# A change to a kernel

A Trainium2 kernel in raw Bass. Each change is traced through the code before it is run; then its result is given, and at the end why.

## The inputs

From the reference program:

~~~python
D_MODEL = 1024
BATCH = 1
SEQ = 256
DEPTH = 2
GRID_W = 64
HEAD_DIM = 128
ATTN_WIDTH = D_MODEL
N_HEADS = ATTN_WIDTH // HEAD_DIM
N_KV_HEADS = 2
GROUP = N_HEADS // N_KV_HEADS
KV_WIDTH = N_KV_HEADS * HEAD_DIM
Q_BLOCK = 128
ROPE_THETA = 10000.0
ROPE_HALF = HEAD_DIM // 2
POOL_WINDOWS = (2, 4, 8, 16)
N_POOL_GROUPS = 4
POOL_WIDTH = D_MODEL // 2
POOL_GROUP_DIM = POOL_WIDTH // N_POOL_GROUPS
IN_COLS = ATTN_WIDTH + 2 * KV_WIDTH + POOL_WIDTH + 2 * D_MODEL
N_PEER_HEADS = 8
PEER_QUERY_DIM = 512
SUBKEY_DIM = PEER_QUERY_DIM // 2
N_KEYS = 128
N_EXPERTS = N_KEYS * N_KEYS
PEER_TOPK = 16
TOKEN_BLOCK = 128
N_ADA = 6
EPS = 1e-6
DEPTH_2 = 4
N_MIXERS = 3
HEAD_DIM_2 = 64
ROT_DIM = HEAD_DIM_2 // 4
ROPE_THETA_2 = 500000.0
NORM_EPS = 1e-6
D_FF = 4 * D_MODEL
DIFF_HEADS = D_MODEL // (2 * HEAD_DIM_2)
DIFF_QK_WIDTH = DIFF_HEADS * 2 * HEAD_DIM_2
DIFF_V_DIM = 2 * HEAD_DIM_2
DIFF_IN = 2 * DIFF_QK_WIDTH + DIFF_HEADS * DIFF_V_DIM
DENSE_Q_BLOCK = 128
MOBA_TOPK = 3
def setup_inputs(seed=0):
    out = dict(first_inputs(seed))
    for name, value in second_inputs(seed + 1).items():
        if name != "x":
            out[name + "_2"] = value
    return out
def setup_inputs(seed=0):
    import zlib
    import numpy as np
    out = dict(_drawn_inputs(seed))
    spreads = {}
    factors = {'q_norm_w': 8.0,
     'k_norm_w': 8.0,
     'pool_scale': 2.972,
     'mlp_norm_g_2': 3.204,
     'diff_lam_q2_2': 4.059,
     'diff_subln_g_2': 3.852,
     'swa_b_in_2': 25.668,
     'swa_sinks_2': 18.377,
     'final_norm_g_2': 7.86}
    for name, (base, spread) in spreads.items():
        noise = np.random.default_rng([zlib.crc32(name.encode()), seed]).standard_normal(out[name].shape)
        drawn = base * np.exp(spread * noise) if base else spread * noise
        out[name] = __import__('jax').numpy.asarray(drawn.astype(out[name].dtype))
    for name, factor in factors.items():
        out[name] = (out[name] * factor).astype(out[name].dtype)
    return out
~~~

## The kernel

This version passes the check below. Parts that the changes do not touch are left out, as marked.

~~~python
from contextlib import ExitStack
import concourse.bass as bass
import numpy as np
from concourse import mybir
F32 = mybir.dt.float32
F32R = mybir.dt.float32r
I32 = mybir.dt.int32
U32 = mybir.dt.uint32
ALU = mybir.AluOpType
ACT = mybir.ActivationFunctionType
AX = mybir.AxisListType.X
P = 128
D = 1024
S = 256
NT = S // P
KC = D // P
UC = 512
RING = 4
# ... lines 19 to 41 left out
IN_UNITS = [(n * UC, UC) for n in range(6)]
# ... lines 43 to 112 left out
class Counts:
    def __init__(self, ring=RING):
        self.ring = ring
        self.unit = 0
        self.lin = 0
# ... lines 118 to 125 left out
        self.slot = [0] * ring
    def next_slot(self):
        s = self.unit % self.ring
# ... lines 129 to 147 left out
NCH = len(CHUNKS)
# ... lines 149 to 159 left out
INS1 = ["x", "c", "ada_w", "ada_b", "norm_mix_w", "w_in", "q_norm_w", "k_norm_w", "w_attn_o",
# ... lines 161 to 166 left out
def program(nc, T, out):
    with ExitStack() as ctx:
        def sb(name, shape, dt=F32):
            return ctx.enter_context(nc.sbuf_tensor(name, shape, dt))
        def sem(name):
            return ctx.enter_context(nc.semaphore(name))
# ... lines 173 to 187 left out
        ring = sb("ring", [P, RING, KC, UC])
# ... lines 189 to 194 left out
        cact = sb("cact", [P, KC])
# ... lines 196 to 198 left out
        sm = sb("sm", [P, 2, NT, S])
        pr = sb("pr", [P, 2, NT, S])
        pT = sb("pT", [P, 2, NT, S])
# ... lines 202 to 223 left out
        lin = ctx.enter_context(nc.psum_tensor("lin", [P, 4, 512], F32))
        psT = ctx.enter_context(nc.psum_tensor("psT", [P, 2, 512], F32))
        psS = ctx.enter_context(nc.psum_tensor("psS", [P, 2, 512], F32))
# ... lines 227 to 229 left out
        mT = pT[:, :, :, :].rearrange("p a b s -> p (a b) s")
        mixT = xn[:, 0, :].rearrange("p (g s) -> p g s", s=S)
        qTx = sm[:, :, :, :].rearrange("p a b s -> p (a b) s")
        skT = [pT[:, 0, :, :].rearrange("p a (b k) -> p (a b) k", k=NKEY),
# ... lines 234 to 236 left out
        skn = ring[:, 2, 0:2, :].rearrange("p j (q d) -> p j q d", q=2)
# ... lines 238 to 241 left out
        small = pT[:, 1, :, :].rearrange("p a s -> p (a s)")
# ... lines 243 to 245 left out
        ring3 = ring[:, 3, :, :].rearrange("p k n -> p (k n)")
        ring2 = ring[:, 2, 2:8, :].rearrange("p k n -> p (k n)")
        pr1 = pr[:, :, :, :].rearrange("p a b s -> p (a b s)")
        sm1 = sm[:, 1, :, :].rearrange("p t s -> p (t s)")
# ... lines 250 to 253 left out
        one_col = tops[:, 0, 0:1]
# ... lines 255 to 258 left out
        def tr_bank(b):
            return (psT, psS)[b // 4 % 2][:, b // 2 % 2, :]
        def gqa_bank(b):
            return {8: psT[:, 0, :], 0: psT[:, 1, :], 2: psT[:, 0, :], 4: psT[:, 1, :], 6: psS[:, 1, :]}[b]
        def swa_bank(b):
            return {8: psS[:, 1, :], 0: psT[:, 0, :], 2: psT[:, 1, :], 4: lin[:, 2, :], 6: lin[:, 3, :]}[b]
# ... lines 265 to 273 left out
        def query_slot(h):
            return (h - 1) % 2
        def query_weights(h):
            return ring[:, query_slot(h), :, :] if h else query0
        def idx_at(cb):
            return psS[:, 0, 32 * (cb % 2):32 * (cb % 2) + TOPK]
        def w_at(cb):
            return psS[:, 0, 32 * (cb % 2) + 16:32 * (cb % 2) + 32]
        mixw = sm[:, 0, :, :].rearrange("p t s -> p (t s)").rearrange("p (g n) -> p g n", g=NPG)
        ones = prow[:, :]
        late_at = [proj[:, b % 2, (b // 2) * 2 * UC:(b // 2 + 1) * 2 * UC].rearrange("p (k n) -> p k n", n=UC) for b in range(4)]
        late_at += [cst("pool")[:, b * 2 * UC:(b + 1) * 2 * UC].rearrange("p (k n) -> p k n", n=UC) for b in range(2)]
        mix_sums = modc[:, 0:4 * NMIX]
        mix_acc = [cst("causal"), cst("band"), pr[:, 0, :, :].rearrange("p a b -> p (a b)"), rope_t[:, :, :].rearrange("p a n -> p (a n)")[:, UC:2 * UC]]
        ada_acc = rope_t[:, :, :].rearrange("p (a b) n -> p a (b n)", a=2)
        sc2 = xn[:, :, :].rearrange("p t (b n) -> p (t b) n", n=256)
        bias_row = vbuf[:, 0:2, :].rearrange("p a d -> p (a d)")
        def split_tensor(name, shape, at):
            return nc.alloc_sbuf_tensor_at(name, shape, F32R, offset=at)
        ws = split_tensor("weights_split", [P, NPC, 2, D], ring_at + 2 * 4 * KC * UC)
        xh = split_tensor("xT_high", [P, KC, S], xT_at)
        xl = split_tensor("xT_low", [P, KC, S], vbuf_at + 2 * 4 * D)
        xl1 = split_tensor("first_xT_low", [P, KC, S], tokb_at)
        a_s = split_tensor("act_split", [P, 2, 2, 4 * S], proj_at)
        def raw_unit(slot):
            if slot < 2:
                return ring[:, slot, :, :].rearrange("p k n -> p (k n)")
            return vbuf[:, 4 * slot - 8:4 * slot - 4, :].rearrange("p b d -> p (b d)")
        def xT_full(g):
            buf = (pr, pT)[g // 2][:, :, :, :].rearrange("p a b s -> p (a b) s")
            return buf[:, 2 * (g % 2):2 * (g % 2) + 2, :]
        def square_scrap(i):
            if i < 8:
                return xn[:, 1, i * P:(i + 1) * P]
            return pr1[:, (i - 8) * P:(i - 7) * P] if i < 16 else sm1[:, (i - 16) * P:(i - 15) * P]
        def rl(b):
            return proj[:, 1, b * 1024:(b + 1) * 1024]
        def raw_piece(slot, p, kind, w):
            if kind == "block":
                return ring[:, slot, :, p * P:(p + 1) * P]
            return ring[:, slot, :, :].rearrange("p k n -> p (k n)")[:, p * w:(p + 1) * w]
        def part(p, which, kind, w):
            a = ws[:, p, which, 0:w]
            return a.rearrange("p (k n) -> p k n", k=KC) if kind == "block" else a
        s_const = sem("const_loaded")
        s_tables = sem("tables_loaded")
        s_c = sem("c_loaded")
        s_wide = sem("wide_params_loaded")
# ... lines 322 to 327 stand in the diff
        mix_done = sem("next_mix_sum_done")
        gates_read = sem("second_gate_rows_read")
        q0_ld = sem("first_query_weights_loaded")
        q_ld = [sem(f"query_slot_loaded{i}") for i in range(2)]
        s_pool = sem("pool_windows_loaded_again")
        s_masks = sem("masks_loaded")
        s_par = sem("params_loaded")
        s_poolw = sem("pool_weights_loaded")
        ld = [sem(f"ring_slot_loaded{i}") for i in range(RING)]
        x_ready = sem("x_ready")
        n_sq = sem("norm_squares")
        n_rec = sem("norm_reciprocal")
        n_rstd = sem("norm_rstd")
        xn_ready = sem("xn_ready")
        tr_done = sem("transposed")
        tr_used = sem("transposes_copied")
        lin_done = sem("linear_done")
        lin_used = sem("linear_copied")
        p_tr = sem("params_transposed")
        p_col = sem("params_in_columns")
        s_cact = sem("c_activated")
        s_ada = sem("ada_done")
        acc_ready = sem("ada_partial_sums_ready")
        qk_ready = sem("qk_ready")
        hn_sq = sem("head_norm_mean_ready")
        hn_rs = sem("head_norm_rstd_ready")
        sc_done = sem("scores_done")
        sc_used = sem("scores_copied")
        sm_max = sem("score_max_ready")
        ex_done = sem("exp_done")
        pn_done = sem("probs_ready")
        pt_copied = sem("probs_transposed_copied")
        pt_done = sem("probs_transposed")
        pv_done = sem("heads_done")
        pv_used = sem("heads_copied")
        pl_mm = sem("pool_matmuls")
        pl_cp = sem("pool_copied")
        tok_ready = sem("attention_rows_ready")
        merged_ready = sem("merged_ready")
        x0_ready = sem("first_tile_x_ready")
        rec0_ready = sem("first_tile_reciprocal")
        rstd0_ready = sem("first_tile_rstd")
        ps0_done = sem("first_tile_scores_done")
        ps0_used = sem("first_tile_scores_copied")
        sk_ld = [sem(f"sub_keys_loaded{i}") for i in range(2)]
        sk_done = sem("sub_keys_transposed")
        sk_used = sem("sub_keys_copied")
        q_done = sem("peer_query_done")
# ... lines 376 to 443 left out
        def _(sp):
            def unit(u, src, *free):
                slot, _ = UNIT_AT[u]
                if free:
                    sp.wait_ge(*free)
                    if free[0] is lo_ready:
                        sp.wait_ge(lo3_ready, free[1] // 3)
                sp.dma_start((raw_unit(slot) if u[0] == "in" or u in FIRST_ADA else ring[:, slot, :, :].rearrange("p k n -> p (k n)"))
                             .rearrange("p (k n) -> p k n", k=KC), src).then_inc(ld[slot], 16)
            def cols_of(w, lo, n):
                return w.rearrange("(k p) n -> p k n", p=P)[:, :, lo:lo + n]
            sp.dma_start(cact[:, :], T["c"].rearrange("a (k p) -> p (a k)", p=P)).then_inc(s_c, 16)
            def params(l):
                sp.dma_start(prow[0:48, :], T["ada_b"][l].rearrange("(r j) -> r j", j=P)).then_inc(s_par, 16)
                sp.dma_start(prow[48:56, :], T["norm_mix_w"][l].rearrange("(r j) -> r j", j=P)).then_inc(s_par, 16)
                sp.dma_start(prow[56:64, :], T["norm_ffn_w"][l].rearrange("(r j) -> r j", j=P)).then_inc(s_par, 16)
                sp.dma_start(prow[64:72, :], T["c"].rearrange("a (r j) -> (a r) j", j=P)).then_inc(s_par, 16)
                sp.dma_start(prow[72:76, :], T["pool_scale"][l].rearrange("(r j) -> r j", j=P)).then_inc(s_par, 16)
            for n in range(NMIX):
                sp.dma_start(ring[:, n, :, :], cols_of(T["ada_w"][0], n * UC, UC)).then_inc(pre_ld[n], 16)
                if n == 1:
                    params(0)
                if n == 2:
                    sp.dma_start(x[:, :, :], T["x"][0].rearrange("(t p) d -> p t d", p=P)).then_inc(s_const, 16)
                    sp.dma_start(const[:, 0:P], T["consts"][:, 0:P]).then_inc(s_const, 16)
            sp.wait_ge(pre_acc, 1)
            def first_unit(w):
                for p in range(NPC):
                    sp.dma_start(ring[:, 0, 2 * p:2 * p + 2, :], cols_of(w, 0, UC)[:, 2 * p:2 * p + 2, :]).then_inc(in0_ld[p], 16)
            first_unit(T["w_in"][0])
            sp.dma_start(const[:, P:CRES], T["consts"][:, P:CRES]).then_inc(s_tables, 16)
            sp.dma_start(posi[:, :], T["positions_2"].rearrange("a (t p) -> p (a t)", p=P)).then_inc(s_rows, 16)
            sp.dma_start(sinks[:, :], T["swa_sinks_2"].to_broadcast([P, 16])).then_inc(s_rows, 16)
            sp.dma_start(rows2[0:32, :], T["attn_norm_g_2"].rearrange("l (r j) -> (l r) j", j=P)).then_inc(s_rows, 16)
            sp.dma_start(rows2[32:64, :], T["mlp_norm_g_2"].rearrange("l (r j) -> (l r) j", j=P)).then_inc(s_rows, 16)
            for slot in range(2):
                sp.dma_start(rows2[64 + 8 * slot:72 + 8 * slot, :], T["diff_subln_g_2"][slot:slot + 1, :].to_broadcast([8, P])).then_inc(s_rows, 16)
            for l in range(DEPTH):
                def w_in(n, *free):
                    unit(("in", n), cols_of(T["w_in"][l], n * UC, UC), *free)
                def ada(n, *free):
                    unit(("ada", n), cols_of(T["ada_w"][l], n * UC, UC), *free)
                def split(n):
                    return lo_ready, 3 * (n + 1)
                def summed(n):
                    return acc_ready, SUM_AT["ada", n] + 1
                if l:
                    sp.wait_ge(last_sum, l)
                ada(4)
# ... lines 493 to 499 stand in the diff
                for g in range(2):
                    lo = (3 * g + 2) * D
                    sp.dma_start(rowb[:, g, :], T["ada_b"][l][lo:lo + D].rearrange("(a d) -> a d", a=1).to_broadcast([P, D])).then_inc(s_wide, 16)
                w_in(2, *split(0))
                ada(6, *summed(4))
                w_in(3, *split(1))
                ada(7, *summed(5))
                if l:
                    sp.dma_start(cst("pool"), T["consts"][:, COFF["pool"][0]:COFF["pool"][1]]).then_inc(s_pool, 16)
                w_in(4, *split(2))
                w_in(5, *split(3))
                ada(8, *summed(6))
                w_in(6, *split(4))
                ada(9, *summed(7))
                w_in(7, *split(5))
                unit(("o", 0), cols_of(T["w_attn_o"][l], 0, UC), *split(6))
                unit(("o", 1), cols_of(T["w_attn_o"][l], UC, UC), *split(7))
                sp.wait_ge(*summed(8))
                sp.dma_start(poolw, T["w_pool_o"][l].rearrange("(k p) n -> p k n", p=P)).then_inc(s_poolw, 16)
                unit(("w", 0), cols_of(T["w_out"][l], 0, UC), lin_done, 8)
                unit(("w", 1), cols_of(T["w_out"][l], UC, UC))
                def query_load(h):
                    sp.dma_start(query_weights(h), cols_of(T["w_query"][l], h * UC, UC)).then_inc(q_ld[query_slot(h)] if h else q0_ld, 16)
                def keys_load(h):
                    sp.dma_start((pr if h < 2 else skn)[:, h % 2, :, :], T["sub_keys"][l][h].rearrange("q n d -> n q d")).then_inc(sk_ld[h % 2], 16)
                def late_quarters(*quarters):
                    for j in quarters if l + 1 < DEPTH else [j for j in quarters if j < 8]:
                        if LATE_BEFORE[j] is not None:
                            sp.wait_ge(late_read, LATE_BEFORE[j] + 1)
                        n, k = j // 4, 2 * (j % 4)
                        src = cols_of(T["ada_w"][l], (10 + n) * UC, UC) if n < 2 else cols_of(T["ada_w"][l + 1], (n - 2) * UC, UC)
                        sp.dma_start(late_at[LATE_BUF[j]], src[:, k:k + 2, :]).then_inc(late_ld[LATE_BUF[j]], 16)
                sp.wait_ge(tr_used, 4 + 5)
                late_quarters(0, 1)
                sp.wait_ge(pv_done, GQA.nout)
                late_quarters(2, 3, 4, 5)
                keys_load(0)
                late_quarters(6, 7)
                query_load(0)
                keys_load(1)
                late_quarters(*range(8, 16), 22, 23, 16, 17)
                sp.wait_ge(s_ada, SUM_AT["ada", 11] + 1)
                sp.dma_start(m8[:, :], T["consts"][:, CRES:CW]).then_inc(s_m8, 16)
                late_quarters(18, 19, 20, 21)
                sp.wait_ge(lin_done, 8 + 7)
                query_load(1)
                sp.wait_ge(lin_done, 8 + 10)
                query_load(2)
# ... lines 548 to 567 left out
                first_unit(T["w_in"][l + 1] if l + 1 < DEPTH else T["diff_w_in_2"][0])
# ... lines 569 to 574 left out
            for i, m in enumerate(MIXERS2):
# ... lines 576 to 581 left out
                w_in, w_o, units = {0: (T["diff_w_in_2"], T["diff_w_out_2"], IN_UNITS),
                                    1: (T["moba_w_in_2"], T["moba_w_out_2"], IN_UNITS),
                                    2: (T["swa_w_in_2"], T["swa_w_out_2"], SWA_UNITS)}[i % 3]
                def unit2(src, kc=KC, cols=UC):
# ... lines 586 to 588 left out
                    dst = ring[:, slot, :, :].rearrange("p k n -> p (k n)")[:, 0:kc * cols]
                    sp.dma_start(dst.rearrange("p (k n) -> p k n", k=kc), src).then_inc(ld[slot], 16)
                for n, (lo, cols) in enumerate(units):
# ... lines 592 to 594 left out
                    unit2(cols_of(w_in[slot], lo, cols), cols=cols)
# ... lines 596 to 606 left out
                with sp.Fori(0, 3) as r:
                    for k, src in enumerate((down[2 * r], up[2 * r + 2], down[2 * r + 1], up[2 * r + 3])):
                        wait_loop(sp, lo_ready, 16 * r + NPC * (u0 + k - RING2 + 1))
                        at = (u0 + k) % RING2
                        dst = ring[:, at, :, :].rearrange("p k n -> p (k n)")
# ... lines 612 to 620 left out
        def _(pe):
# ... lines 622 to 676 left out
            def three(out_ap, lhs, rhs, first, last):
                pe.matmul(out_ap, lhs[0], rhs[0], start=first, stop=False, skip_group_check=True)
                pe.matmul(out_ap, lhs[1], rhs[0], start=False, stop=False, skip_group_check=True)
                return pe.matmul(out_ap, lhs[0], rhs[1], start=False, stop=last, skip_group_check=True)
# ... lines 681 to 704 left out
            def attention(C, m, v_piece=None, late=None, v_at=DENSE_AT, early=None):
# ... lines 706 to 708 left out
                for i in range(m.nsub + 4):
# ... lines 710 to 713 left out
                    if i < m.nsub:
                        g = C.sc + i
                        qb, kb, lo, hi = m.score_operands(i)
                        if g >= 2:
                            pe.wait_ge(sc_used, g - 1)
                        for t in range(NT):
                            n = m.keys(t)
                            mm = pe.matmul(psS[:, g % 2, t * S:t * S + n], qkT[lo:hi, qb, t * P:(t + 1) * P],
                                           qkT[lo:hi, kb, 0:n], start=True, stop=True)
                        mm.then_inc(sc_done, 1)
                    o = m.head_at(i, 2)
                    if o is not None:
                        g = C.out + o
                        pe.wait_ge(*((ex_done, C.sc + o + 1) if m.join == 1 else (pn_done, C.pn + o + 1)))
                        if g >= 2:
                            pe.wait_ge(pt_copied, g - 1)
                        for n, (kt, t) in enumerate(m.blocks()):
                            mm = pe.transpose(psT[:, g % 2, n * P:(n + 1) * P],
                                              pr[:, g % 2, t, kt * P:(kt + 1) * P], ident)
                        mm.then_inc(pt_done, 1)
                    if early is not None and i == m.nsub + 2:
                        early()
                    o = m.head_at(i, 3)
                    if o is not None:
                        if v_piece is not None and o * m.width in (0, UC):
                            pe.wait_ge(lin_used, C.lin - (o == 0))
                        values(C, m, o)
                C.sc += m.nsub
                C.out += m.nout
                C.pn += m.nout if m.join == 2 else 0
            def values(C, m, o):
                g = C.out + o
                pe.wait_ge(pt_copied, g + 1)
                if g >= 2:
                    pe.wait_ge(pv_used, g - 1)
                a, b = m.v_at(o)
                probsT = pT[:, g % 2, :, :].rearrange("p a s -> p (a s)")
                for t in range(NT):
                    mine = [(n, kt) for n, (kt, tt) in enumerate(m.blocks()) if tt == t]
                    for n, kt in mine:
                        mm = pe.matmul(lin[:, g % 2, t * m.width:(t + 1) * m.width],
                                       probsT[:, n * P:(n + 1) * P], proj[:, kt, a:b],
                                       start=(kt == 0), stop=(kt == mine[-1][1]))
                mm.then_inc(pv_done, 1)
            def mix_sum(n, first=False):
                acc = ada_acc[:, 0, :] if first else mix_acc[n]
                pe.wait_ge(*((pre_acc, n // 2 + 1) if first else (mix_acc_ready, n + 1)))
                for j in range(4):
# ... lines 762 to 776 stand in the diff
                                   start=False, stop=True, skip_group_check=True)
                mm.then_inc(pre_sum, 1)
            def ada_sum(n):
                q = SUM_AT["ada", n]
                pe.wait_ge(acc_ready, q + 1)
                acc = ada_acc[:, q % 2, :]
                row = {4: psS[:, 1, :], 5: psT[:, 1, :], 10: psS[:, 1, :], 11: psS[:, 1, :]}
                if n in row:
                    mm = pe.matmul(row[n], ones, acc, start=True, stop=True)
                else:
                    for j in range(4):
                        mm = pe.matmul(psS[:, 0, 4 * n + j:4 * n + j + 1], acc[:, j * P:(j + 1) * P], ones[:, 0:1],
                                       start=True, stop=True)
# ... lines 790 to 797 stand in the diff
                pe.wait_ge(s_par, 80)
                pe.transpose(psT[:, 0, 0:76], prow[0:76, :], ident[0:76, 0:76]).then_inc(p_tr, 1)
# ... lines 800 to 806 stand in the diff
                        if p == 2 and 1 <= n < 5:
                            ada_sum(3 + n)
                        if p == 3 and n == 7:
                            ada_sum(8)
                    return at
                for n in range(8):
                    first_linear(C, n, sums_in(n))
                    if n == 4:
                        pe.wait_ge(gate_read, 1)
                        pe.wait_ge(s_pool if l else s_tables, 16)
                        pe.wait_ge(lin_used, 4)
                        for g in range(NPG):
                            for kt in range(NT):
                                lo = COFF["pool"][0] + (g * NT + kt) * S
                                mm = pe.matmul(psT[:, g // 2, (g % 2) * S:(g % 2 + 1) * S],
                                               proj[:, kt, 1536 + g * P:1536 + (g + 1) * P], const[:, lo:lo + S],
                                               start=(kt == 0), stop=(kt == NT - 1))
                        mm.then_inc(pl_mm, 1)
                    if n == 5:
                        pe.wait_ge(pl_cp, 1)
                        pe.wait_ge(s_wide, 80)
                        for g in range(NPG):
                            mm = pe.matmul(psT[:, g // 2, (g % 2) * S:(g % 2 + 1) * S], mixw[:, g, :], mT[:, g, :],
                                           start=True, stop=True)
                        mm.then_inc(pl_mm, 1)
                pe.wait_ge(pl_cp, 2)
                pe.wait_ge(qk_ready, 1)
                gqa_columns(C, 8)
                gqa_columns(C, 0)
                ada_sum(9)
                for i in range(3):
                    gqa_columns(C, 2 + 2 * i, C.tr - 1 if i < 2 else None)
                pe.wait_ge(lin_used, C.lin)
                attention(C, GQA)
                pe.wait_ge(pt_copied, C.out)
                pe.wait_ge(pv_used, 4)
                tr0, lin0 = C.tr, C.lin
                later = l + 1 < DEPTH
                def token_group(g):
                    tr_group(C, [tokb[:, t, (2 * g + b) * P:(2 * g + b + 1) * P] for b in range(2) for t in range(NT)])
                def half_linear(bank, t, lhs, kc, rhs, at=None):
                    for k in range(kc):
                        if at is not None:
                            at(k)
                        mm = pe.matmul(lin[:, bank, :], lhs[:, k, t * P:(t + 1) * P], rhs[:, k, :],
                                       start=(k == 0), stop=(k == kc - 1))
                    C.lin += 1
                    mm.then_inc(lin_done, 1)
                def row_group(bank, src):
# ... lines 856 to 870 left out
                def out_columns(u):
                    slot, landed = UNIT_AT["w", u]
                    pe.wait_ge(ld[slot], landed)
                    return ring[:, slot, :, :]
                def early_keys(h):
                    pe.wait_ge(sk_ld[h], 16)
                    for q in range(2):
                        for c in range(2):
                            mm = pe.transpose(psS[:, 1, (2 * q + c) * NKEY:(2 * q + c + 1) * NKEY],
                                              pr[:, h, q, c * P:(c + 1) * P], ident)
                    mm.then_inc(sk_done, 1)
                def tile_query(h, t):
                    w = query_weights(h)
                    for b in range(4):
                        for k in range(KC):
                            mm = pe.matmul(psS[:, 1, b * P:(b + 1) * P], w[:, k, b * P:(b + 1) * P],
                                           xT[:, k, t * P:(t + 1) * P], start=(k == 0), stop=(k == KC - 1))
                    mm.then_inc(q_done, 1)
                def tile_scores(h, t):
                    pe.wait_ge(q_used, 1 + CHUNKS.index((h, t)))
                    for q in range(2):
                        for c in range(2):
                            mm = pe.matmul(psS[:, 1, (2 * t + q) * NKEY:(2 * t + q + 1) * NKEY],
# ... lines 894 to 896 left out
                def query_keys(h):
# ... lines 898 to 904 left out
                    for q in range(2):
                        for c in range(2):
                            mm = pe.transpose(psS[:, 1, (2 * q + c) * NKEY:(2 * q + c + 1) * NKEY],
# ... lines 908 to 910 left out
                def query_rows(h, part):
# ... lines 912 to 916 left out
                    for k in range(KC):
                        mm = pe.matmul(psS[:, 1, (b % 2) * S:(b % 2 + 1) * S], query_weights(h)[:, k, b * P:(b + 1) * P],
# ... lines 919 to 921 left out
                def key_scores(h):
                    pe.wait_ge(q_used, 2 * h + 2)
                    for t in range(NT):
                        for q in range(2):
                            for c in range(2):
                                mm = pe.matmul(psS[:, 1, (2 * t + q) * NKEY:(2 * t + q + 1) * NKEY],
# ... lines 928 to 930 left out
                def indices_by_pair(c):
# ... lines 932 to 934 left out
                    pe.matmul(idx_at(c), rep_i[:, c % 2, :], cst("g16"), start=True, stop=True,
                              skip_group_check=True).then_inc(it_done, 1)
                def weights_by_pair(c):
# ... lines 938 to 940 left out
                    pe.matmul(w_at(c), rep_w, cst("g16"), start=True, stop=True, skip_group_check=True).then_inc(wt_done, 1)
                def expert_sum(c):
                    t = CHUNKS[c][1]
                    last = c >= NCH - NT
                    pe.wait_ge(wst_ready, c + 1)
                    for s in range(NSET):
# ... lines 947 to 951 left out
                        for half in range(2):
                            for b in range(4):
                                mm = pe.matmul(lin[32 * b:32 * b + 32, 2 * half + t, :], wst[:, c % 2, 4 * b + s, :],
                                               vrow(SETROWS * s + b)[:, half * 512:(half + 1) * 512], start=False, stop=last and s == NSET - 1,
                                               skip_group_check=True)
# ... lines 957 to 975 left out
                for k in range(KC):
# ... lines 977 to 982 left out
                    for u in range(2):
                        mm = pe.matmul(lin[:, u, :], xT[:, k, 0:P], ring[:, u, k, :], start=(k == 0), stop=(k == KC - 1))
# ... lines 985 to 998 left out
                def second_tile_attn(k0, k1):
                    for k in range(k0, k1):
                        mm = pe.matmul(lin[:, 2, :], xT[:, k, P:2 * P], ring[:, 0, k, :], start=(k == 0), stop=(k == KC - 1))
# ... lines 1002 to 1033 left out
                half_linear(1, 1, xT, KC, ring[:, 1, :, :])
# ... lines 1035 to 1069 left out
                for b in range(4):
                    mm = pe.matmul(lin[:, b, :], ident, cst("zero"), start=True, stop=False, skip_group_check=True)
# ... lines 1072 to 1088 left out
            def row_groups(C, first, used=None):
# ... lines 1090 to 1093 left out
                for k in range(2 * first, 2 * first + 4, 2):
# ... lines 1095 to 1118 left out
            for i, m in enumerate(MIXERS2):
# ... lines 1120 to 1181 left out
                def up(n, b, q0):
                    if not (isinstance(n, int) and n + ub < 2):
                        wait_loop(pe, rl_done, n + (ub - 1))
                    for p in range(NPC):
                        wait_loop(pe, lo_ready, q0 + (p + 1))
                        for k in range(KC):
                            w = [ws[:, p, q, k * P:(k + 1) * P] for q in range(2)]
                            mm = three((psS, psT)[b][:, p // 2, (p % 2) * S:(p % 2 + 1) * S], w,
                                       (xh[:, k, :], xl[:, k, :]), k == 0, k == KC - 1)
                        mm.then_inc(pc_used, 1)
                def first_up(q0):
                    if ub:
                        pe.wait_ge(rl_done, ub - 1)
                    for kh in range(2):
                        for p in range(NPC):
# ... lines 1197 to 1200 left out
                            for k in range(4 * kh, 4 * kh + 4):
                                w = [ws[:, p, q, k * P:(k + 1) * P] for q in range(2)]
                                mm = three(psS[:, p // 2, (p % 2) * S:(p % 2 + 1) * S], w,
# ... lines 1204 to 1237 left out
                for b in range(4):
                    pe.matmul(lin[:, b, 0:2], ident, cst("zero")[:, 0:2], start=True, stop=False, skip_group_check=True)
# ... lines 1240 to 1249 left out
        def _(act):
# ... lines 1251 to 1259 left out
                    act.activation(st[:, 11:12], ident[:, 0:1], ACT.Sqrt)
                n = C.norm
                for t in range(NT):
                    if t:
                        act.wait_ge(n_sq, 2 * n + 1)
                    elif n:
                        act.wait_ge(n_rstd, n)
                    if layer is not None:
                        wait_loop(act, x_done, 2 * layer + (t + 1), alone=True)
                    act.activation(tokb[:, 0, :], x[:, t, :], ACT.Square, accum_out=st[:, t:t + 1]).then_inc(n_sq, 1)
                act.wait_ge(n_rec, n + 1)
                act.activation(st[:, 4:6], st[:, 2:4], ACT.Sqrt).then_inc(n_rstd, 1)
                C.norm += 1
                C.xn += 2
            def attention(C, m, beside=None):
                for i in range(m.nsub + 2):
                    if beside is not None:
                        beside(i)
                    if m.head_at(i, 1) is not None:
                        g = C.out + m.head_at(i, 1)
                        act.wait_ge(pt_done, g + 1)
                        if g >= 2:
                            act.wait_ge(pv_done, g - 1)
                        n = P * len(m.blocks())
                        act.activation(pT[:, g % 2, :, :].rearrange("p a s -> p (a s)")[:, 0:n], psT[:, g % 2, 0:n],
                                       ACT.Copy).then_inc(pt_copied, 1)
                    if i < m.nsub:
                        g = C.sc + i
                        act.wait_ge(*((sm_max, i + 1) if m is SWA else (sc_used, g + 1)))
                        o = C.out + i // m.join
                        if m.join == 1:
                            if o >= 2:
                                act.wait_ge(pt_done, o - 1)
                        elif i >= 4:
                            act.wait_ge(pn_done, C.pn + i // 2 - 1)
                        for t in range(NT):
                            if m.join == 1:
                                to = pr[:, g % 2, t, 0:m.keys(t)]
                            else:
                                to = pair_exp(i, t)[:, 0:m.keys(t)]
                            low = (st[:, 12 + 2 * (g % 2) + t:13 + 2 * (g % 2) + t] if m is SWA else smax[:, g % 2, t:t + 1])
                            a = act.activation(to, sm[:, g % 2, t, 0:m.keys(t)], ACT.Exp, bias=low, scale=-1.0,
                                               accum_out=esum[:, i, t:t + 1])
                        if m is SWA:
                            a = act.activation(esink[:, i, :], st[:, 12 + 2 * (g % 2):14 + 2 * (g % 2)],
                                               ACT.Exp, bias=sinks[:, i:i + 1])
                        a.then_inc(ex_done, 1)
                C.sc += m.nsub
                C.out += m.nout
# ... lines 1309 to 1319 stand in the diff
                        if l == 0:
                            act.wait_ge(*((pre_acc, 2) if p < 2 else (pre_sum, NMIX)))
                        elif p == 0:
                            act.wait_ge(last_sum, l)
                        act.wait_ge(in0_ld[p], 16 * l + 16)
                    elif p == 0:
                        act.wait_ge(ld[slot], landed)
                    if n:
                        act.wait_ge(*((pc_used, 3 * (n - 1) + p + 1) if p < NPC - 1 else (lin_done, n)))
                    act.activation(part(p, 0, "flat", D), raw_unit(slot)[:, p * D:(p + 1) * D], ACT.Copy).then_inc(hi_ready, 1)
                for p in range(NPC):
                    first_high(0, p)
                for p in range(NPC):
                    act.wait_ge(xf_ready, p + 1)
                    act.activation(xh[:, 2 * p:2 * p + 2, :].rearrange("p k s -> p (k s)"),
                                   xT_full(p).rearrange("p k s -> p (k s)"), ACT.Copy).then_inc(xh_ready, 1)
                for n in range(8):
                    if n < 7:
                        for p in range(NPC):
                            first_high(n + 1, p)
                    if n == 3:
                        act.wait_ge(hn_sq, 1)
                        act.activation(st[:, 44:64], st[:, 24:44], ACT.Sqrt).then_inc(hn_rs, 1)
                    act.wait_ge(lin_done, C.lin + 1)
                    pair = 2 * (C.lin % 2)
                    a = act.activation(proj[:, :, n * UC:(n + 1) * UC], lin[:, pair:pair + 2, :],
                                       ACT.Copy if n < 4 else ACT.Sigmoid)
                    a.then_inc(lin_used, 1)
                    C.lin += 1
                    if n == 2:
                        act.wait_ge(lin_used, 3)
                        for t in range(NT):
                            for h in range(NQ1 + NKV1):
                                i = 10 * t + h
                                a = act.activation(square_scrap(i), proj[:, t, h * P:(h + 1) * P], ACT.Square,
                                                   accum_out=st[:, 24 + i:25 + i])
                        a.then_inc(hd_sq, 1)
                    if n == 4:
                        act.wait_ge(pl_mm, 1)
                        act.activation(mT.rearrange("p a s -> p (a s)"), x_row, ACT.Copy).then_inc(pl_cp, 1)
                    if n == 5:
                        act.wait_ge(pl_mm, 2)
                        act.wait_ge(p_col, 1)
                        for g in range(NPG):
                            a = act.activation(mixT[:, g, :], psT[:, g // 2, (g % 2) * S:(g % 2 + 1) * S], ACT.Copy, scale=pcol[:, 72 + g:73 + g])
                        a.then_inc(pl_cp, 1)
                attention(C, GQA)
                act.activation(st[:, 11:12], ident[:, 0:1], ACT.Sqrt)
                def norm_row(t, ready, rec, rstd):
# ... lines 1369 to 1372 left out
                def keys_copy(h):
                    act.wait_ge(sk_done, h + 1)
                    act.activation(skT[h % 2].rearrange("p a k -> p (a k)"), psS[:, 1, :], ACT.Copy).then_inc(sk_used, 1)
                def tile_query_copy(h, t):
                    act.wait_ge(q_done, 1 + CHUNKS.index((h, t)))
                    act.activation(qTx[:, :, t * P:(t + 1) * P], psS[:, 1, :].rearrange("p (b n) -> p b n", b=4), ACT.Copy).then_inc(q_used, 1)
                def query_copies(h):
                    keys_copy(h)
                    for half in range(2):
                        act.wait_ge(q_done, 2 * h + half + 1)
                        lo = 2 - 2 * half
                        act.activation(qTx[:, lo:lo + 2, :].rearrange("p a s -> p (a s)"), psS[:, 1, :], ACT.Copy).then_inc(q_used, 1)
                def token_rows(t):
                    act.activation(x_row, tokb[:, t, :], ACT.Copy).then_inc(xr_ready, 1)
# ... lines 1387 to 1442 left out
            def high_at(slot, landed, q0, kind, w, first=False, pieces=range(NPC)):
# ... lines 1444 to 1448 left out
                for p in pieces:
                    if first_of_all:
                        act.wait_ge(in0_ld[p], 16 * DEPTH + 16)
                    if not first:
                        wait_loop(act, pc_used, q0 + (p + 1 - NPC))
                    act.activation(part(p, 0, kind, w), raw_piece(slot, p, kind, w), ACT.Copy).then_inc(hi_ready, 1)
            def high(kind="flat", w=D):
                q0 = NPC * C.unit
                slot, landed = C.next_slot()
                high_at(slot, landed, q0, kind, w, first=(q0 == 0))
            def high_with_xT(C, gains, kind="flat", w=D):
                q0 = NPC * C.unit
                slot, landed = C.next_slot()
                high_at(slot, landed, q0, kind, w, first=(q0 == 0), pieces=range(0, 2))
                xT_high(C, gains, 0, 4)
                high_at(slot, landed, q0, kind, w, first=(q0 == 0), pieces=range(2, NPC))
                xT_high(C, gains, 4, KC)
            def xT_high(C, gains, k0=0, k1=KC, banks=None):
                for k in range(k0, k1, 2):
                    act.wait_ge(tr_done, C.tr + 1)
                    src = psT[:, C.tr % 2, :] if banks is None else banks[k // 2]
                    if gains is None:
                        a = act.activation(xh[:, k:k + 2, :].rearrange("p k s -> p (k s)"), src, ACT.Copy)
                    else:
                        for b in range(2):
                            a = act.activation(xh[:, k + b, :], src[:, b * S:(b + 1) * S], ACT.Copy,
# ... lines 1475 to 1477 left out
            for i, m in enumerate(MIXERS2):
# ... lines 1479 to 1485 left out
                def projected(n, done):
                    act.wait_ge(pc_used, done)
                    pair = 2 * (C.lin % 2)
                    for t in range(NT):
                        a = act.activation(proj[:, t, n * UC:(n + 1) * UC], lin[:, pair + t, :], ACT.Copy, scale=st[:, 4 + t:5 + t])
# ... lines 1491 to 1530 left out
                def relu(n, b):
# ... lines 1532 to 1534 left out
                    act.activation(rl(b), (psS, psT)[b][:, :, :].rearrange("p b n -> p (b n)"), ACT.Relu).then_inc(rl_done, 1)
                def act_high(n, b):
                    wait_loop(act, sq_done, n + (ub + 1))
                    act.activation(a_s[:, b, 0, :], rl(b), ACT.Copy).then_inc(ahi_done, 1)
# ... lines 1539 to 1568 left out
        def _(dve):
# ... lines 1570 to 1668 left out
            def xT_low(C, gains, k0=0, k1=KC, banks=None):
                for k in range(k0, k1, 2):
# ... lines 1671 to 1690 left out
            def attention(C, m, after=None, beside=None):
                for i in range(m.nsub + 4):
                    if beside is not None:
                        beside(i)
                    if i < m.nsub:
# ... lines 1696 to 1699 left out
                        for t in range(NT):
                            n = m.keys(t)
                            mask = cst(m.mask)[:, t * S:t * S + n]
                            ins = dve.tensor_tensor_reduce(sm[:, g % 2, t, 0:n], psS[:, g % 2, t * S:t * S + n], mask, -1.0, 3e38,
# ... lines 1704 to 1773 left out
            def partial_sums(acc, w, ready, half=None):
                if half != 1:
                    link(dve.tensor_scalar(acc, w[0], cact[:, 0:1], None, ALU.mult))
                for k in {None: range(1, len(w)), 0: range(1, KC // 2), 1: range(KC // 2, KC)}[half]:
                    ins = dve.scalar_tensor_tensor(out=acc, in0=w[k], scalar=cact[:, k:k + 1], in1=acc,
# ... lines 1779 to 1792 left out
            def late_quarters(lo, hi, last):
                for j in range(lo, min(hi, last)):
# ... lines 1795 to 1802 left out
                    for b in range(2):
                        k, w = 2 * (j % 4) + b, late_at[LATE_BUF[j]][:, b, :]
                        if k == 0:
                            ins = dve.tensor_scalar(acc, w, cact[:, 0:1], None, ALU.mult)
                        else:
                            ins = dve.scalar_tensor_tensor(out=acc, in0=w, scalar=cact[:, k:k + 1], in1=acc, op0=ALU.mult, op1=ALU.add)
# ... lines 1809 to 1812 left out
            def mod_columns(a, w):
# ... lines 1814 to 1816 left out
                sums = psS[:, 0, lo:lo + 16] if a else mix_sums[:, :]
# ... lines 1818 to 1825 left out
            dve.memset(one_col, 1.0).then_inc(pchain, 1)
# ... lines 1827 to 1829 left out
            def first_mix_unit(n):
                dve.wait_ge(pre_ld[n], 16)
                if n == 2:
                    dve.wait_ge(pre_sum, 2)
                partial_sums(ada_acc[:, n % 2, :], [ring[:, n, k, :] for k in range(KC if n < 3 else KC // 2)], pre_acc)
# ... lines 1835 to 1837 left out
            for l in range(DEPTH):
# ... lines 1839 to 1844 left out
                if l == 0:
# ... lines 1846 to 1848 left out
                    dve.wait_ge(pre_sum, NMIX)
                    link(dve.tensor_copy(mix_sums[:, :], psS[:, 0, 256:256 + 4 * NMIX]))
# ... lines 1851 to 1883 left out
                gate_row(0, 0, psS[:, 1, :])
# ... lines 1885 to 2007 left out
                gate_row(1, 0, psS[:, 1, :])
                dve.sem_inc(gates_read, 1)
                norm_row(0)
                gate_row(1, 1, psS[:, 1, :])
# ... lines 2012 to 2023 left out
                def topk_part(c, part):
                    h, t = CHUNKS[c]
                    cb = c % 4
                    if part == 0 and c < 4:
                        dve.wait_ge(ps0_done, c + 1)
                        link(dve.tensor_copy(topb[:, 2 * t:2 * t + 2, 0, :], psS[:, 1, 2 * t * NKEY:(2 * t + 2) * NKEY].rearrange("p (a n) -> p a n", n=NKEY)))
                        dve.sem_inc(ps0_used, 1)
                    elif part == 0 and t == 0:
                        dve.wait_ge(ps_done, h - 1)
                        link(dve.tensor_copy(topb[:, :, 0, :], psS[:, 1, :].rearrange("p (a n) -> p a n", n=NKEY)))
# ... lines 2034 to 2136 left out
                if later:
                    dve.wait_ge(mix_done, NMIX)
                    link(dve.tensor_copy(mix_sums[:, :], psS[:, 0, 256:256 + 4 * NMIX]))
# ... lines 2140 to 2439 left out
~~~

## The check

Each version is built for the chip and then run in the instruction-level simulator with its race detector on. The run must end, and the outputs must be finite and agree with the reference within bounds. A version can fail by a data race, a semaphore race, a deadlock, NaN or inf, wrong values, a read of memory that it has not written, or a refusal by the build. The simulator fills memory that was never written with NaN and refuses most reads of bytes that still belong to an earlier tile.

## Change 1, to the kernel above

~~~diff
--- before.py
+++ after.py
@@ -322,6 +322,8 @@
         pre_ld = [sem(f"first_mix_unit_loaded{i}") for i in range(NMIX)]
         pre_acc = sem("first_mix_partial_sums_ready")
         pre_sum = sem("first_mix_sums_done")
+        pre_row = sem("first_mix_row_done")
+        pre_copied = sem("first_mix_row_copied")
         late_ld = [sem(f"late_unit_quarter_loaded{i}") for i in range(6)]
         late_read = sem("late_unit_quarter_read")
         mix_acc_ready = sem("next_mix_partial_sums_ready")
@@ -493,7 +495,7 @@
                 sp.dma_start(wrow[:, 0, :], T["q_norm_w"][l].rearrange("(a d) -> a d", a=1).to_broadcast([P, HD1])).then_inc(s_wide, 16)
                 sp.dma_start(wrow[:, 1, :], T["k_norm_w"][l].rearrange("(a d) -> a d", a=1).to_broadcast([P, HD1])).then_inc(s_wide, 16)
                 sp.dma_start(mixw[:, :, :], T["pool_mix_w"][l].rearrange("g c d -> c g d")).then_inc(s_wide, 16)
-                w_in(1, pre_sum, 2)
+                w_in(1, pre_row, 1)
                 ada(5)
                 if l:
                     sp.wait_ge(x_done, 2 * l + 2)
@@ -762,15 +764,20 @@
                     mm = pe.matmul(psS[:, 0, 256 + 4 * n + j:256 + 4 * n + j + 1], acc[:, j * P:(j + 1) * P],
                                    one_col if first else cst("iota")[:, 1:2], start=True, stop=True, skip_group_check=True)
                 mm.then_inc(pre_sum if first else mix_done, 1)
-            def mix_columns(n, k0):
+            def mix_row(n, k0):
                 pe.wait_ge(pre_ld[n], 16)
+                for k in range(k0, KC):
+                    mm = pe.matmul(lin[0:1, n // 2, :], cact[:, k:k + 1], ring[:, n, k, :], start=(k == k0), stop=(k == KC - 1))
+                mm.then_inc(pre_row, 1)
+            def mix_columns(n, first, last):
+                pe.wait_ge(pre_copied, n // 2 + 1)
                 for j in range(4):
-                    for k in range(k0, KC):
-                        mm = pe.matmul(psS[:, 0, 256 + 4 * n + j:256 + 4 * n + j + 1], ring[:, n, k, j * P:(j + 1) * P], cact[:, k:k + 1],
-                                       start=(k == k0 and (j == 0 or k0 == 0)), stop=(k == KC - 1 and k0 == 0), skip_group_check=True)
-                if k0 == 0:
+                    mm = pe.matmul(psS[:, 0, 256 + 4 * n + j:256 + 4 * n + j + 1], pT[0:1, n // 2, :, :].rearrange("p t s -> p (t s)")[:, j * P:(j + 1) * P],
+                                   one_col[0:1, :], start=first and (last or j == 0), stop=last, skip_group_check=True)
+                if last:
                     mm.then_inc(pre_sum, 1)
             def last_mix_rest():
+                mix_columns(3, True, False)
                 pe.wait_ge(pre_acc, 3)
                 for j in range(4):
                     mm = pe.matmul(psS[:, 0, 256 + 12 + j:256 + 13 + j], ada_acc[:, 1, j * P:(j + 1) * P], one_col,
@@ -790,8 +797,9 @@
                 mm.then_inc(s_ada, 1)
             pe.wait_ge(pchain, 2)
             pe.wait_ge(s_cact, 1)
-            mix_columns(1, 0)
+            mix_row(1, 0)
             mix_sum(0, first=True)
+            mix_columns(1, True, True)
             pe.wait_ge(s_const, 32)
             for l in range(DEPTH):
                 C = Counts()
@@ -800,7 +808,7 @@
                 C.tr = 0
                 if l == 0:
                     mix_sum(2, first=True)
-                    mix_columns(3, KC // 2)
+                    mix_row(3, KC // 2)
                 norm(C, None if l else last_mix_rest)
                 def sums_in(n):
                     def at(p):
@@ -1309,11 +1317,17 @@
                 C.pn += m.nout if m.join == 2 else 0
             act.wait_ge(s_c, 16)
             act.activation(cact[:, :], cact[:, :], ACT.Silu).then_inc(s_cact, 1)
+            def mix_row_copy(i):
+                act.wait_ge(pre_row, i + 1)
+                act.activation(pT[0:1, i, :, :].rearrange("p t s -> p (t s)"), lin[0:1, i, :], ACT.Copy).then_inc(pre_copied, 1)
+            mix_row_copy(0)
             act.wait_ge(s_const, 32)
             for l in range(DEPTH):
                 C = Counts()
                 chain[0] = 0
                 norm(C, l)
+                if l == 0:
+                    mix_row_copy(1)
                 def first_high(n, p):
                     slot, landed = UNIT_AT["in", n] if n else (0, None)
                     if n == 0:
~~~

### Trace

1. The hunks in order.
 - Two semaphores are added: `pre_row` and `pre_copied`.
 - SP: `w_in(1, pre_sum, 2)` becomes `w_in(1, pre_row, 1)`, a refill of a ring slot.
 - PE: `mix_row` writes `lin[0:1, n // 2, :]`. `mix_columns` now reads `pT[0:1, n // 2]` and `one_col[0:1, :]` and writes `psS[:, 0, 256 + 4n + j]`. `last_mix_rest` first calls `mix_columns(3, True, False)`.
 - PE start: `mix_row(1, 0)`, `mix_sum(0)`, `mix_columns(1, True, True)`.
 - PE at l == 0: `mix_row(3, KC // 2)` replaces the former columns.
 - ACT: `mix_row_copy(0)` comes before the `s_const` wait, and `mix_row_copy(1)` after `norm(C, l)`.

2. Operand shapes. In `mix_row`, `cact[:, k:k + 1]` is stationary with K=128, M=1, and `ring[:, n, k, :]` is moving with N=512. The output is one partition by 512 fp32, 2048 bytes, exactly one bank. In `mix_columns` the stationary is [1,128] on partition 0 and the moving operand is [1,1] on partition 0, so the output is [128,1]. All are fp32, and PE reads SBUF and writes PSUM. The ACT copy reads [1,512] PSUM and writes [1,512] SBUF. These are legal.

3. Values. For n=1, k runs 0..7 with start at k=0 and stop at 7, so the row is the sum over k and p of c times weight. Multiplying slice j by 1.0 over K=1 puts element j*128+m on partition m, the layout of the old product. For n=3, k runs 4..7. DVE sums `range(KC if n < 3 else KC // 2)`, that is k 0..3. No term is missing or doubled.

4. Accumulation bits in psS bank 0. Does a start destroy a finished sum? The Trainium skill's PSUM page says that a first matmul clears bits over the bank and written quadrants, not data. `mix_sum(0)` writes columns 256..259. `mix_columns(1, True, True)` then starts on 260..263 and keeps those data. `mix_sum(2)` does 264..267. In the rest, `start=first and (last or j == 0)` is true only at j=0 for column 268. Columns 269..271 find clear bits and overwrite. The following `ada_acc` matmuls with `start=False` find set bits and add. No other start stands between the two loops, so the sums are right.

5. `pre_sum` counts. The order of the first two increments is swapped: `mix_sum(0)` gives 1 and `mix_columns(1)` gives 2. DVE's `dve.wait_ge(pre_sum, 2)` before reusing `ada_acc[:, 0]` still includes `mix_sum(0)`. `mix_sum(2)` gives 3. `mix_columns(3, True, False)` gives none, and the rest gives 4, which is NMIX. The thresholds remain reachable and every increment comes from PE in order.

6. Ring slots. Could SP refill while PE reads? `pre_row` 1 is attached to the last matmul of `mix_row(1)`, and matmuls complete in program order, so slot 1 is read by then. `UNIT_AT` is left out. If the unit instead lay in slot 0, SP's `sp.wait_ge(pre_acc, 1)` already covers its DVE reader. At l=1 the wait is met at once, as the old one was. Slot 3 is read by `mix_row(3)`. ACT's overwrite through `ws` pieces 2 and 3 waits for `(pre_sum, NMIX)`, later in the PE stream than `mix_row(3)`. Pieces 0 and 1 cover slot 2 and wait for `pre_acc` 2.

7. `lin` banks. Row 1 goes to bank 0, row 3 to bank 1. PE writing bank 1 while ACT reads bank 0 is no collision. Could the first linear overwrite bank 1 before ACT copies it? PE runs `pe.wait_ge(pre_copied, n // 2 + 1)`, value 2, inside `last_mix_rest`, passed to `norm` ahead of the linear loop. The body of PE `norm` is left out. The fourth `pre_sum`, on which ACT's pieces 2 and 3 of the first unit depend, can only come from that call. The linear therefore cannot finish its first pass without it, and the call's place as an argument of `norm` puts it before the linear.

8. `pT` lifetime. `xT_full(2)` and `xT_full(3)` lie on `pT[:, 0]` and `pT[:, 1]`, the very staging bytes. Can the transposed x land while a row is staged? The ACT write of row 3 precedes `pre_copied` 2, PE reads it next, and `pre_sum` 4 follows. DVE has `dve.wait_ge(pre_sum, NMIX)` and then copies `mix_sums`, the columns the modulation takes. `xh` is a plain Copy of `xT_full`, so modulation must already be in it, and its writes must follow that wait. The fill lines themselves are left out. On the printed data flow both rows are dead by then. `small` also lies on `pT[:, 1]`; no printed early writer of it appears.

9. First-write checks. `pT[0:1, i]` is written in full, 512 values, by the copy before the `pre_copied` wait ends. `lin[0:1, i, :]` is written in full before `pre_row` reaches i+1. `one_col` comes from the DVE memset counted by `pchain`, which PE awaits. `cact` is awaited through `s_cact`. No unwritten byte is read.

10. Deadlock, first round. ACT: Silu, then wait `pre_row` 1. PE: `pchain`, `s_cact`, `pre_ld[1]`, then `mix_row(1)` increments. PE `mix_sum(0)` needs `pre_acc` 1 from DVE, which needs only slot 0 and `cact`. Then `pre_copied` 1 comes from ACT and `pre_sum` reaches 2, releasing DVE's unit 2. No cycle.

11. Deadlock, second round. ACT reaches `mix_row_copy(1)` only after `norm`, which waits for `n_rec` from DVE. PE's rest waits for that copy, and DVE waits for `pre_sum` 4. This would close a cycle if DVE's `pre_sum` 4 wait stood before its reciprocal. The DVE lines at the head of the layer loop are left out. The printed wait sits in an `if l == 0` block after hidden lines, where the norm naturally stands; nothing printed shows the reverse. PE `mix_row(3)` needs only `pre_ld[3]`, and `mix_sum(2)` needs `pre_acc` 2, so `pre_row` 2 arrives without ACT beyond round one. This stays a residual risk.

12. Semaphore race. `pre_row` has two increments, both PE, with waits at 1 and 2; `pre_copied` has two, both ACT, with waits at 1 and 2. Each threshold is met by one increment only.

13. Weighing. No certain fault was found. The riskiest access is ACT's late write to `pT[0:1, 1]` beside `xT_full(3)`. `dve.wait_ge(pre_sum, NMIX)` closes it through PE's `pre_copied` wait. The open point is the hidden place of DVE's norm, which could turn step 11 into a hang. The forecast is a pass.

Verdict before the run: it passes the check (chance of passing: 80 in 100).

### Result

The version passed the check.

## Why change 1 passed

A near version failed with a data race:

~~~text
RaceCondition: Single-core race (core 0)
WRITE(sm) without proper synchronization with prior op WRITE(sm) that updates wide_params_loaded to 48, but this WRITE only waited on wide_params_loaded >= 0. The prior op is SDMA packets on HWDGE queue of SP (qSPDynamicHW) engines 0,1,2,3,4,5,6,7,8,9,10,11,12,13,14,15 (#26 on engine 0).
Prior Instruction I-84 :  SP DMACopy out=[dt.float32@sm_set:[[1024, 128], [128, 4], [1, 128]]] in=[dt.float32@in_pool_mix_w_set:[[128, 128], [16384, 4], [1, 128]]] queue=qSPDynamicHW mode=Copy oob_is_err=True cce_op=AluOpType.bypass single_packet=False ant_dge_precooked=True  update:S[wide_params_loaded]+=16
[cut]
~~~

From that version to this one:

~~~diff
--- before.py
+++ after.py
@@ -773,5 +773,5 @@
                 pe.wait_ge(pre_copied, n // 2 + 1)
                 for j in range(4):
-                    mm = pe.matmul(psS[:, 0, 256 + 4 * n + j:256 + 4 * n + j + 1], sm[0:1, n // 2, :, :].rearrange("p t s -> p (t s)")[:, j * P:(j + 1) * P],
+                    mm = pe.matmul(psS[:, 0, 256 + 4 * n + j:256 + 4 * n + j + 1], pT[0:1, n // 2, :, :].rearrange("p t s -> p (t s)")[:, j * P:(j + 1) * P],
                                    one_col[0:1, :], start=first and (last or j == 0), stop=last, skip_group_check=True)
                 if last:
@@ -1320,5 +1320,5 @@
             def mix_row_copy(i):
                 act.wait_ge(pre_row, i + 1)
-                act.activation(sm[0:1, i, :, :].rearrange("p t s -> p (t s)"), lin[0:1, i, :], ACT.Copy).then_inc(pre_copied, 1)
+                act.activation(pT[0:1, i, :, :].rearrange("p t s -> p (t s)"), lin[0:1, i, :], ACT.Copy).then_inc(pre_copied, 1)
             mix_row_copy(0)
             act.wait_ge(s_const, 32)
~~~

The riskiest point is where the row is staged between `lin` and the column matmuls. ACT writes `pT[0:1, i, :, :]`, and no printed DMA writes `pT` at that time.

In the near version the staging was `sm[0:1, i, :, :]`. `mixw` is a view of `sm[:, 0, :, :]`, and SP fills it with `sp.dma_start(mixw[:, :, :], ...)`, incrementing `s_wide`. The message names that DMA: "WRITE(sm)", `in_pool_mix_w_set`, `wide_params_loaded` to 48, against a WRITE(sm) that waited on 0. The second write is not identified by instruction, but the only write that the diff moves off `sm` is ACT's copy, and of its two calls only `mix_row_copy(0)` writes the half of `sm` that `mixw` covers. ACT waits there only for `pre_row`, while SP's path to that DMA shows no wait on `pre_copied`. Moving both the write and the read to `pT` removes the overlap.

Within `pT` the order is kept by `act.wait_ge(pre_row, i + 1)`, `pe.wait_ge(pre_copied, n // 2 + 1)` and then `pre_sum`, on which DVE waits with `dve.wait_ge(pre_sum, NMIX)`. The later fill of `xT_full(2)` and `xT_full(3)` stands in lines left out.

The deciding rule comes from the message: an SP DMA's write and an engine's write of the same bytes need a semaphore wait between them.

On a chip. No chip run of this version is shown, and a pass in the simulator leaves that open.

The trace in hindsight. The forecast was right. Steps 7 to 10 carry it: bank, staging bytes, first writes and first-round waits. Step 8 asked about other uses of the staging bytes, the place where the near version failed, and closed it by data flow with the `xT_full` fill and DVE lines left out.

Step 7's place of the rest call inside `norm`, step 6's `UNIT_AT` and step 11's DVE order also rested on left-out lines.

The pass settles, for this simulator run, step 11's doubt of a hang and step 8's of an overlap. The recounts hold: four `pre_sum` increments, two each of `pre_row` and `pre_copied`, k 0 to 3 plus 4 to 7.

To carry over. When a staging row is put into a reused buffer, list every view of those bytes, prefetching DMAs included, and check that a wait orders each writer against the new write.
